# A change to a kernel

A Trainium2 kernel in Tile for eight cores. Each change is traced through the code before it is run; then its result is given, and at the end why.

## The inputs

From the reference program:

~~~python
D_MODEL = 1024
BATCH = 1
SEQ = 1024
DEPTH = 1
ATTN_W = D_MODEL // 2
N_ATTN_HEADS = 8
HEAD_DIM = ATTN_W // N_ATTN_HEADS
POOL_W = D_MODEL - ATTN_W
POOL_WINDOWS = (2, 4, 8, 16)
POOL_C = POOL_W // len(POOL_WINDOWS)
IN_COLS = 3 * ATTN_W + N_ATTN_HEADS + POOL_W
D_FF = 2816
CONV_W = 3
Q_BLOCK = 128
EPS = 1e-6
kernel_name = "hybrid_fox_pool_convffn_adaln"
_drawn_inputs = setup_float32
def setup_float32(seed: int = 0) -> dict:
    key = jax.random.key(0)
    ks = jax.random.split(key, 18)
    f32 = jnp.float32
    nrm = lambda k, shape, s: jax.random.normal(k, shape, f32) * s
    return {
        "x": nrm(ks[0], (BATCH, SEQ, D_MODEL), 1.0),
        "c": nrm(ks[1], (BATCH, D_MODEL), 1.0),
        "mod_w": nrm(ks[2], (DEPTH, D_MODEL, 6 * D_MODEL), 0.5 * D_MODEL ** -0.5),
        "mod_b": nrm(ks[3], (DEPTH, 6 * D_MODEL), 0.02),
        "norm1_g": 1.0 + nrm(ks[4], (DEPTH, D_MODEL), 0.02),
        "norm2_g": 1.0 + nrm(ks[5], (DEPTH, D_MODEL), 0.02),
        "w_in": nrm(ks[6], (DEPTH, D_MODEL, IN_COLS), D_MODEL ** -0.5),
        "b_f": jax.random.uniform(ks[7], (DEPTH, N_ATTN_HEADS), f32, 1.0, 6.0),
        "pool_w": nrm(ks[8], (DEPTH, len(POOL_WINDOWS), POOL_C, POOL_C), POOL_C ** -0.5),
        "pool_scale": 1.0 + nrm(ks[9], (DEPTH, POOL_W), 0.1),
        "w_out": nrm(ks[10], (DEPTH, ATTN_W + POOL_W, D_MODEL), (ATTN_W + POOL_W) ** -0.5),
        "ffn_up": nrm(ks[11], (DEPTH, D_MODEL, 2 * D_FF), D_MODEL ** -0.5),
        "ffn_conv_w": nrm(ks[12], (DEPTH, CONV_W, 2 * D_FF), CONV_W ** -0.5),
        "ffn_conv_b": nrm(ks[13], (DEPTH, 2 * D_FF), 0.02),
        "ffn_down": nrm(ks[14], (DEPTH, D_FF, D_MODEL), D_FF ** -0.5),
        "final_g": 1.0 + nrm(ks[15], (D_MODEL,), 0.02),
    }
def setup_float32(seed=0):
    import zlib
    import numpy as np
    out = dict(_drawn_inputs(seed))
    spreads = {}
    factors = {'norm1_g': 8.0, 'norm2_g': 8.0, 'pool_scale': 3.004, 'ffn_conv_b': 8.0, 'final_g': 2.855}
    for name, (base, spread) in spreads.items():
        noise = np.random.default_rng([zlib.crc32(name.encode()), seed]).standard_normal(out[name].shape)
        drawn = base * np.exp(spread * noise) if base else spread * noise
        out[name] = __import__('jax').numpy.asarray(drawn.astype(out[name].dtype))
    for name, factor in factors.items():
        out[name] = (out[name] * factor).astype(out[name].dtype)
    return out
def setup_inputs():
    return {k: jnp.asarray(v).astype(jnp.bfloat16) for k, v in setup_float32(0).items()}
~~~

## The kernel

This version passes the check below.

~~~python
import numpy as np
import ml_dtypes
from concourse import mybir
import concourse.bass as bass
BF = mybir.dt.bfloat16
F32 = mybir.dt.float32
A = mybir.AluOpType
AF = mybir.ActivationFunctionType
AX = mybir.AxisListType
G8 = [list(range(8))]
ALL = ("core_a", "core_b", "hbm")
NEG = -1.0e30
EPS = 1e-6
FT = ((0, 128), (128, 128), (256, 96))
def input_shard_spec():
    return {
        "w_out": (None, None, "core_a"),
        "ffn_down": (None, None, "core_a"),
        "final_g": ("core_a",),
    }
def _tables():
    k = np.arange(128)
    eye = np.eye(128, dtype=np.float32)
    sb = np.zeros((128, 384), np.float32)
    sb[:, 0:128] = eye
    sb[:, 128:256] = np.where(k[None, :] > k[:, None], NEG, 0.0)
    sb[:, 256:384] = np.where(k[:, None] > k[None, :], NEG, 0.0)
    sf = np.zeros((128, 384), np.float32)
    sf[:, 0:128] = eye
    sf[:, 128:256] = (k[:, None] <= k[None, :])
    sf[:, 256:384] = 1.0
    pb = np.zeros((8, 128, 272), np.float32)
    pf = np.zeros((8, 128, 10), np.float32)
    for r in range(8):
        w = (2, 4, 8, 16)[r // 2]
        d = k[None, :] - k[:, None]
        inside = (d >= 0) & (d < w)
        pb[r, :, 0:128] = inside / float(w) - eye
        pb[r, :, 128:256] = inside / np.minimum(k + 1, w)[None, :] - eye
        d2 = (k[None, :16] + 128) - k[:, None]
        pb[r, :, 256:272] = (d2 < w) / float(w)
        pf[r, :, 0] = 1.0 - r // 4
        pf[r, :, 1] = r // 4
        pf[r, :, 2 + r % 4] = 1.0
        pf[r, :, 6 + r % 4] = 1.0
    return sb.astype(ml_dtypes.bfloat16), sf, pb.astype(ml_dtypes.bfloat16), pf
def kernel(tc, ins, outs):
    nc = tc.nc
    ET = mybir.EngineType
    with tc.manual_schedule(engines={ET.PE, ET.Activation, ET.DVE, ET.SP}):
        _body(tc, ins, outs)
def _body(tc, ins, outs):
    nc = tc.nc
    out = outs[0][0]
    n_sb, n_sf, n_pb, n_pf = _tables()
    t_sb = nc.inline_tensor(n_sb)
    t_sf = nc.inline_tensor(n_sf)
    t_pb = nc.inline_tensor(n_pb)
    t_pf = nc.inline_tensor(n_pf)
    SYNC = mybir.DependencyInfo(mybir.DependencyClass.Sync, mybir.DependencyReason.DATA)
    def after(later, earlier):
        tc.add_manual_dep(later.ins, earlier.ins.name, SYNC, reason="load order")
    x = ins["x"][0]
    mod_w = ins["mod_w"][0].rearrange("(k p) f -> p k f", p=128)
    w_in = ins["w_in"][0].rearrange("(k p) f -> p k f", p=128)
    w_out = ins["w_out"][0]
    up = ins["ffn_up"][0].rearrange("(k p) f -> p k f", p=128)
    dma = nc.sync.dma_start
    V, S, P, TE = nc.vector, nc.scalar, nc.gpsimd, nc.tensor
    from contextlib import ExitStack
    with ExitStack() as st:
        sb = st.enter_context(tc.sbuf_pool(name="sb", bufs=1))
        wk = st.enter_context(tc.sbuf_pool(name="wk", bufs=2))
        ps = st.enter_context(tc.psum_pool(name="ps", bufs=1))
        def mm_bank(shape=(128, 512), dtype=F32):
            return ps.tile(list(shape), dtype, name="mm", tag="mm", bufs=6)
        def T(name, shape, dtype=BF, tag=None):
            return sb.tile(list(shape), dtype, name=name, tag=tag or name)
        xn = T("xn", [128, 8, 1024], tag="b16a")
        xv = x.rearrange("(t p) f -> p t f", p=128)
        vec = T("vec", [29, 128])
        mbv = T("mbv", [2, 128])
        cst = T("cst", [128, 384])
        S.dma_start(out=vec[0:8, :], in_=ins["c"][:, :].rearrange("a (k p) -> (a k) p", p=128))
        S.dma_start(out=xn[:, 0, :], in_=xv[:, 0, :])
        S.preload_act_table_set("natural_log_exp_and_others")
        dma(out=cst[:], in_=t_sb[:, :])
        pid = nc.sync.partition_id()
        mw1 = T("mw1", [128, 8, 256], tag="s4")
        for a in range(2):
            dma(out=mw1[:, 4 * a:4 * a + 4, :], in_=mod_w[:, 4 * a:4 * a + 4, bass.ds(pid * 256, 256)])
        mb = ins["mod_b"][0:1, :]
        dma(out=mbv[:], in_=mb[:, bass.ds(pid * 256, 256)].rearrange("a (k p) -> (a k) p", p=128))
        for t in range(1, 4):
            dma(out=xn[:, t, :], in_=xv[:, t, :])
        dma(out=vec[24:28, :], in_=mb[:, bass.ds(pid * 512 + 2048, 512)].rearrange("a (k p) -> (a k) p", p=128))
        dma(out=vec[8:16, :], in_=ins["norm1_g"][0:1, :].rearrange("a (k p) -> (a k) p", p=128))
        dma(out=vec[16:24, :], in_=ins["norm2_g"][0:1, :].rearrange("a (k p) -> (a k) p", p=128))
        for a in range(2):
            dma(out=vec[28:29, 64 * a:64 * a + 64], in_=ins["pool_scale"][0:1, bass.ds(pid * 64, 64)])
        win = T("win", [128, 8, 257])
        pwt = T("pwt", [128, 64])
        wug = T("wug", [128, 8, 128], tag="s2a")
        bf_b = T("bf_b", [128, 1])
        gate0 = dma(out=win[:, :, 0:64], in_=w_in[:, :, bass.ds(pid * 64, 64)])
        dma(out=win[:, :, 64:128], in_=w_in[:, :, bass.ds(pid * 64 + 512, 64)])
        dma(out=wug[:], in_=w_in[:, :, bass.ds((pid // 2) * 128 + 1544, 128)])
        dma(out=pwt[:], in_=ins["pool_w"][0][bass.ds(pid // 2, 1), :, bass.ds((pid % 2) * 64, 64)].rearrange("a c d -> (a c) d"))
        dma(out=win[:, :, 128:192], in_=w_in[:, :, bass.ds(pid * 64 + 1024, 64)])
        dma(out=win[:, :, 256:257], in_=w_in[:, :, bass.ds(pid + 1536, 1)])
        dma(out=bf_b[:], in_=ins["b_f"][0:1, bass.ds(pid, 1)].to_broadcast([128, 1]))
        cfs = T("cfs", [128, 384], F32)
        dma(out=cfs[:], in_=t_sf[:, :])
        for t in range(4, 8):
            dma(out=xn[:, t, :], in_=xv[:, t, :])
        cpb = T("cpb", [128, 272])
        dma(out=cpb[:], in_=t_pb[bass.ds(pid, 1), :, :].rearrange("a p f -> (a p) f"))
        cpf = T("cpf", [128, 10], F32)
        dma(out=cpf[:], in_=t_pf[bass.ds(pid, 1), :, :].rearrange("a p f -> (a p) f"))
        mw2 = T("mw2", [128, 8, 512], tag="b8")
        for a in range(2):
            dma(out=mw2[:, 4 * a:4 * a + 4, :], in_=mod_w[:, 4 * a:4 * a + 4, bass.ds(pid * 512 + 2048, 512)])
        wc = T("wc", [128, 8, 512])
        dma(out=wc[0:64, :, :], in_=w_out[0:512, :].rearrange("(r p) f -> p r f", p=64))
        dma(out=wc[64:128, :, :], in_=w_out[512:1024, :].rearrange("(r p) f -> p r f", p=64))
        xo = T("xo", [128, 2, 512])
        rbp = pid % 4
        chp = pid // 4
        for h in range(2):
            dma(out=xo[:, h, :], in_=x[bass.ds(rbp * 128 + h * 512, 128), bass.ds(chp * 512, 512)])
        cwn = T("cwn", [8, 352])
        for gv in range(2):
            dma(out=cwn[3 * gv:3 * gv + 3, :], in_=ins["ffn_conv_w"][0][:, bass.ds(pid * 352 + gv * 2816, 352)])
            dma(out=cwn[6 + gv:7 + gv, :], in_=ins["ffn_conv_b"][0:1, bass.ds(pid * 352 + gv * 2816, 352)])
        wup = T("wup", [128, 8, 704])
        for a in range(4):
            for gv in range(2):
                dma(out=wup[:, 2 * a:2 * a + 2, gv * 352:(gv + 1) * 352],
                    in_=up[:, 2 * a:2 * a + 2, bass.ds(pid * 352 + gv * 2816, 352)])
        fgb = T("fgb", [128, 512])
        gate1 = dma(out=fgb[:], in_=ins["final_g"][:].unsqueeze(0).to_broadcast([128, 512]))
        wd = T("wd", [128, 3, 8, 512])
        dv = ins["ffn_down"][0].rearrange("(r c) f -> c r f", c=352)
        for i, (o, m) in enumerate(FT):
            for a in range(4):
                dma(out=wd[0:m, i, 2 * a:2 * a + 2, :], in_=dv[o:o + m, 2 * a:2 * a + 2, :])
        ident, maskS, maskT = cst[:, 0:128], cst[:, 128:256], cst[:, 256:384]
        identf, tri, onesf = cfs[:, 0:128], cfs[:, 128:256], cfs[:, 256:384]
        bandm, band0, bandh = cpb[:, 0:128], cpb[:, 128:256], cpb[:, 256:272]
        sel0, sel1, pmask = cpf[:, 0:1], cpf[:, 1:2], cpf[:, 2:10]
        mixg = [T(f"mixg{h}", [128, 8, 128]) for h in range(2)]
        m2g = T("m2g", [128, 8, 4], F32)
        x1g = [T(f"x1g{h}", [128, 8, 512]) for h in range(2)]
        sqg = [T(f"sqg{h}", [128, 8], F32) for h in range(2)]
        fg = [[T(f"fg{h}{i}", [128, 8, 128]) for i in range(3)] for h in range(2)]
        fsg = [T(f"fsg{h}", [128, 8], F32) for h in range(2)]
        m1g = T("m1g", [128, 8, 2], F32)
        dsts = [m1g, m2g, *mixg, *x1g, *sqg, *fg[0], *fg[1], *fsg]
        block = tc.collective(replica_groups=G8, shared_outs=[d[:] for d in dsts], sems=16)
        cc = block.__enter__()
        s_m1, s_m2, s_mix0, s_mix1, s_x0, s_x1, s_q0, s_q1, s_y0, s_y1, *s_f = cc.sems
        late = {}
        ones_b = T("ones_b", [128, 1])
        P.memset(ones_b[:], 1.0)
        nhalf = T("nhalf", [128, 4], F32)
        P.memset(nhalf[:], -0.5)
        qa = T("qa", [128, 1024])
        ka = T("ka", [128, 1024])
        va = T("va", [128, 8, 130])
        P.memset(qa[64:128, :], 0.0)
        P.memset(ka[64:128, :], 0.0)
        P.memset(qa[64:67, :], 1.0)
        P.memset(ka[96:98, :], 1.0)
        P.memset(va[:, :, 64:65], 1.0)
        def gather(dst, src, sem, pattern="R p f -> S p R f"):
            inc = cc.remote_dma_broadcast_einops(dst, src, remote_sem=sem, repeat=pattern)
            cc.wait_inc(sem, inc, acquire=[dst])
        def a2a(dst, src, sem):
            inc = cc.remote_dma_broadcast_einops(dst, src, remote_sem=sem, rearrange="R p S f -> S p R f")
            cc.wait_inc(sem, inc, acquire=[dst])
        def mean_eps(dst, ssq):
            V.tensor_scalar(out=dst, in0=ssq, scalar1=1.0 / 1024.0, scalar2=EPS, op0=A.mult, op1=A.add)
        ctp = mm_bank([128, 8], BF)
        TE.transpose(ctp[:], vec[0:8, :], ident[0:8, 0:8])
        cs = T("cs", [128, 8], F32)
        V.tensor_copy(out=cs[:], in_=ctp[:])
        ce = T("ce", [128, 8], F32)
        S.activation(out=ce[:], in_=cs[:], func=AF.Exp, scale=-1.0)
        V.tensor_scalar(out=ce[:], in0=ce[:], scalar1=1.0, scalar2=None, op0=A.add)
        V.reciprocal(out=ce[:], in_=ce[:])
        V.tensor_tensor(out=cs[:], in0=cs[:], in1=ce[:], op=A.mult)
        cact = T("cact", [128, 8, 2])
        V.tensor_copy(out=cact[:, :, 0], in_=cs[:])
        V.tensor_tensor(out=cact[:, :, 1], in0=cs[:], in1=cact[:, :, 0], op=A.subtract)
        def matvec(name, w, n, bias):
            p = mm_bank([128, n, 2])
            for i in range(n):
                for k in range(8):
                    TE.matmul(p[:, i, :], w[:, k, i * 128:(i + 1) * 128], cact[:, k, :], start=(k == 0), stop=(k == 7))
            m = T(name, [128, n], F32)
            V.tensor_tensor(out=m[:], in0=p[:, :, 0], in1=bias, op=A.add)
            return m, V.tensor_tensor(out=m[:], in0=m[:], in1=p[:, :, 1], op=A.add)
        vecT = T("vecT", [128, 29], F32)
        xT = T("xT", [128, 8, 1024], tag="b16b")
        ssx = T("ssx", [128, 8], F32)
        rsx = T("rsx", [128, 8], F32)
        rhl = T("rhl", [128, 8, 2])
        rsb = T("rsb", [128, 1024], F32)
        def x_transpose(t):
            tp = mm_bank([128, 1024], BF)
            for k in range(8):
                TE.transpose(tp[:, k * 128:(k + 1) * 128], xn[:, t, k * 128:(k + 1) * 128], ident)
            dst = xT[:, :, t * 128:(t + 1) * 128]
            src = tp[:].rearrange("p (k f) -> p k f", k=8)
            if t % 2:
                V.tensor_copy(out=dst, in_=src)
            else:
                S.copy(out=dst, in_=src)
        def x_gram(t):
            gp = mm_bank([128, 128])
            for k in range(8):
                v = xT[:, k, t * 128:(t + 1) * 128]
                TE.matmul(gp[:], v, v, start=(k == 0), stop=(k == 7))
            junk = wk.tile([128, 128], BF, name="junk")
            V.scalar_tensor_tensor(out=junk[:], in0=gp[:], scalar=1.0, in1=ident, op0=A.mult, op1=A.mult, accum_out=ssx[:, t:t + 1])
        def x_rstd(h):
            b = slice(4 * h, 4 * h + 4)
            mean_eps(rsx[:, b], ssx[:, b])
            S.activation(out=rsx[:, b], in_=rsx[:, b], func=AF.Ln)
            S.activation(out=rsx[:, b], in_=rsx[:, b], func=AF.Exp, scale=-0.5)
            V.tensor_copy(out=rhl[:, b, 0], in_=rsx[:, b])
            V.tensor_tensor(out=rhl[:, b, 1], in0=rsx[:, b], in1=rhl[:, b, 0], op=A.subtract)
        def x_rbc(h):
            rp = mm_bank()
            for j in range(4):
                for c in range(2):
                    TE.matmul(rp[:, j * 128:(j + 1) * 128], rhl[:, 4 * h + j, c:c + 1].to_broadcast([128, 128]), ident, start=(c == 0), stop=(c == 1))
            S.copy(out=rsb[:, h * 512:(h + 1) * 512], in_=rp[:])
        wuT = T("wuT", [128, 8, 128], tag="s2b")
        def pool_weights():
            tp = mm_bank([128, 1024], BF)
            for k in range(8):
                TE.transpose(tp[:, k * 128:(k + 1) * 128], wug[:, k, :], ident)
            S.copy(out=wuT[:].rearrange("p k f -> p (k f)"), in_=tp[:])
            up_ = mm_bank([128, 8, 64])
            for k in range(8):
                TE.matmul(up_[:, k, :], wuT[:, k, :], pwt[:], start=True, stop=True)
            V.tensor_copy(out=win[:, :, 192:256], in_=up_[:])
        a1 = T("a1", [128, 8], F32)
        sh1 = T("sh1", [128, 8])
        bqk = T("bqk", [128, 1], F32)
        bq8 = T("bq8", [64, 1], F32)
        bvu = T("bvu", [128, 129], F32)
        def scale_qk():
            bqp = mm_bank([128, 1])
            for k in range(8):
                TE.matmul(bqp[:], win[:, k, 0:128], sh1[:, k:k + 1], start=(k == 0), stop=(k == 7))
            V.tensor_copy(out=bqk[:], in_=bqp[:])
            V.tensor_scalar(out=bq8[:], in0=bqk[0:64, :], scalar1=0.125, scalar2=None, op0=A.mult)
            for k in range(8):
                if k % 2:
                    S.mul(out=win[:, k, 0:128], in_=win[:, k, 0:128], mul=a1[:, k:k + 1])
                else:
                    V.tensor_scalar(out=win[:, k, 0:128], in0=win[:, k, 0:128], scalar1=a1[:, k:k + 1], scalar2=None, op0=A.mult)
        def scale_vuf():
            bvp = mm_bank([128, 129])
            for k in range(8):
                TE.matmul(bvp[:], sh1[:, k:k + 1].to_broadcast([128, 128]), win[:, k, 128:257], start=(k == 0), stop=(k == 7))
            V.tensor_copy(out=bvu[:], in_=bvp[:])
            V.tensor_tensor(out=bvu[:, 128:129], in0=bvu[:, 128:129], in1=bf_b[:], op=A.add)
            for k in range(8):
                if k % 2:
                    S.mul(out=win[:, k, 128:257], in_=win[:, k, 128:257], mul=a1[:, k:k + 1])
                else:
                    V.tensor_scalar(out=win[:, k, 128:257], in0=win[:, k, 128:257], scalar1=a1[:, k:k + 1], scalar2=None, op0=A.mult)
        zf = T("zf", [128, 8], F32)
        lf = T("lf", [128, 8], F32)
        fs = T("fs", [128, 8, 3])
        def project_qk(h):
            tok = slice(h * 512, (h + 1) * 512)
            qp = mm_bank()
            for k in range(8):
                TE.matmul(qp[:], win[:, k, 0:128], xT[:, k, tok], start=(k == 0), stop=(k == 7))
            qt = wk.tile([128, 512], F32, name="qt", bufs=1)
            V.tensor_tensor(out=qt[:], in0=qp[:], in1=rsb[:, tok], op=A.mult)
            S.activation(out=qa[0:64, tok], in_=qt[0:64, :], func=AF.Identity, bias=bq8[:], scale=0.125)
            V.tensor_scalar(out=ka[0:64, tok], in0=qt[64:128, :], scalar1=bqk[64:128, :], scalar2=None, op0=A.add)
        def project_vuf(t):
            vp = mm_bank([128, 129])
            for k in range(8):
                TE.matmul(vp[:], xT[:, k, t * 128:(t + 1) * 128], win[:, k, 128:257], start=(k == 0), stop=(k == 7))
            V.scalar_tensor_tensor(out=zf[:, t:t + 1], in0=vp[:, 128:129], scalar=rsx[:, t:t + 1], in1=bvu[:, 128:129], op0=A.mult, op1=A.add)
            V.scalar_tensor_tensor(out=va[:, t, :].rearrange("p (a f) -> p a f", a=2)[:, :, 0:64],
                                   in0=vp[:, 0:128].rearrange("p (a f) -> p a f", a=2), scalar=rsx[:, t:t + 1],
                                   in1=bvu[:, 0:128].rearrange("p (a f) -> p a f", a=2), op0=A.mult, op1=A.add)
        def forget_a(h):
            b = slice(4 * h, 4 * h + 4)
            mn = wk.tile([128, 4], F32, name="mn")
            V.tensor_scalar(out=mn[:], in0=zf[:, b], scalar1=0.0, scalar2=None, op0=A.min)
            na = wk.tile([128, 4], F32, name="na")
            V.scalar_tensor_tensor(out=na[:], in0=mn[:], scalar=2.0, in1=zf[:, b], op0=A.mult, op1=A.subtract)
            S.activation(out=na[:], in_=na[:], func=AF.Exp)
            S.activation(out=na[:], in_=na[:], func=AF.Ln, bias=1.0)
            V.tensor_tensor(out=lf[:, b], in0=mn[:], in1=na[:], op=A.subtract)
        def forget_b(h):
            b = slice(4 * h, 4 * h + 4)
            fp = mm_bank([128, 4])
            TE.matmul(fp[:], tri, lf[:, b], start=True, stop=False)
            for t in range(4 * h + 3):
                o = max(0, t + 1 - 4 * h)
                TE.matmul(fp[:, o:4], onesf, lf[:, t:t + 1].to_broadcast([128, 4 - o]), start=False, stop=(t == 4 * h + 2))
            nf = wk.tile([128, 4], F32, name="nf")
            V.tensor_scalar(out=fs[:, b, 0], in0=fp[:], scalar1=-1.0, scalar2=None, op0=A.mult)
            V.scalar_tensor_tensor(out=nf[:], in0=fp[:], scalar=-1.0, in1=fs[:, b, 0], op0=A.mult, op1=A.subtract)
            V.tensor_copy(out=fs[:, b, 1], in_=nf[:])
            V.tensor_tensor(out=fs[:, b, 2], in0=nf[:], in1=fs[:, b, 1], op=A.subtract)
        def forget_c(h):
            tp = mm_bank()
            for j in range(4):
                TE.matmul(tp[64:67, j * 128:(j + 1) * 128], fs[:, 4 * h + j, :], ident, start=True, stop=True)
            S.copy(out=ka[64:67, h * 512:(h + 1) * 512], in_=tp[64:67, :])
        mix = [T(f"mix{h}", [128, 2, 512]) for h in range(2)]
        mneg = T("mneg", [128, 2, 8], F32)
        mhl = T("mhl", [128, 8, 2])
        pTs = [None, None]
        def pool_part(h):
            pp = mm_bank()
            for j in range(4):
                t = 4 * h + j
                TE.matmul(pp[64:128, j * 128:(j + 1) * 128], va[:, t, 65:129], band0 if t == 0 else bandm, start=True, stop=(t == 0))
                if t > 0:
                    TE.matmul(pp[64:128, j * 128:j * 128 + 16], va[:, t - 1, 65:129], bandh, start=False, stop=True)
            S.activation(out=mix[h][64:128, 0, :], in_=pp[64:128, :], func=AF.Identity, bias=0.0, scale=vecT[64:128, 28:29])
            P.tensor_copy(out=mix[h][64:128, 1, :], in_=mix[h][64:128, 0, :])
        def s_rows(i):
            n = (i + 1) * 128
            for c, c0 in enumerate(range(0, n, 512)):
                c1 = min(n, c0 + 512)
                sn = mm_bank()
                TE.matmul(sn[:, 0:c1 - c0], qa[0:67, i * 128:(i + 1) * 128], ka[0:67, c0:c1], start=True, stop=c1 != n)
                if c1 == n:
                    TE.matmul(sn[:, i * 128 - c0:n - c0], ident, maskS, start=False, stop=True)
                V.tensor_reduce(out=mneg[:, c, i:i + 1], in_=sn[:, 0:c1 - c0], axis=AX.X, op=A.max, negate=True)
        def s_max(h):
            hb = slice(4 * h, 4 * h + 4)
            if h:
                V.tensor_tensor(out=mneg[:, 0, hb], in0=mneg[:, 0, hb], in1=mneg[:, 1, hb], op=A.min)
            V.tensor_copy(out=mhl[:, hb, 0], in_=mneg[:, 0, hb])
            V.tensor_tensor(out=mhl[:, hb, 1], in0=mneg[:, 0, hb], in1=mhl[:, hb, 0], op=A.subtract)
        def s_max_t(h):
            tp = mm_bank()
            for j in range(4):
                TE.matmul(tp[96:98, j * 128:(j + 1) * 128], mhl[:, 4 * h + j, :], ident, start=True, stop=True)
            V.tensor_copy(out=qa[96:98, h * 512:(h + 1) * 512], in_=tp[96:98, :])
        def s_cols(h, j):
            if pTs[h] is None:
                pTs[h] = T(f"pT{h}", [128, 4 * h + 4, 512], tag=("pT0", "b8")[h])
            lo = max(j - 4 * h, 0) * 128
            sp = ps.tile([128, 512], F32, name="sp", tag="sp", bufs=2)
            TE.matmul(sp[:, lo:512], ka[0:98, j * 128:(j + 1) * 128], qa[0:98, h * 512 + lo:(h + 1) * 512], start=True, stop=(j < 4 * h))
            if j >= 4 * h:
                TE.matmul(sp[:, lo:lo + 128], ident, maskT, start=False, stop=True)
            S.activation(out=pTs[h][:, j, lo:512], in_=sp[:, lo:512], func=AF.Exp)
        def attn_out(h):
            pv = mm_bank([128, 4, 65])
            for qi in range(4):
                for j in range(4 * h + qi + 1):
                    TE.matmul(pv[:, qi, :], pTs[h][:, j, qi * 128:(qi + 1) * 128], va[:, j, 0:65], start=(j == 0), stop=(j == 4 * h + qi))
            rc = wk.tile([128, 4, 1], F32, name="rc")
            V.reciprocal(out=rc[:], in_=pv[:, :, 64:65])
            at = wk.tile([128, 4, 64], BF, name="at")
            V.tensor_tensor(out=at[:], in0=pv[:, :, 0:64], in1=rc[:].to_broadcast([128, 4, 64]), op=A.mult)
            return at
        def attn_mix(h, at):
            tp2 = mm_bank([64, 512], BF)
            for qi in range(4):
                TE.transpose(tp2[:, qi * 128:(qi + 1) * 128], at[:, qi, :], ident)
            V.tensor_copy(out=mix[h][0:64, 0, :], in_=tp2[:])
            S.copy(out=mix[h][0:64, 1, :], in_=tp2[:])
            a2a(mixg[h][:], mix[h][:].rearrange("p c (r f) -> p (c r) f", r=4), (s_mix0, s_mix1)[h])
        m2v = m2g[:].rearrange("p r i -> p (r i)")
        g1 = T("g1", [128, 4], F32)
        g2 = T("g2", [128, 4], F32)
        a2o = T("a2o", [128, 4], F32)
        a2 = T("a2", [128, 8], F32)
        sh2 = T("sh2", [128, 8])
        def pick(t, lo, hi):
            V.tensor_scalar(out=t[:], in0=lo, scalar1=sel0, scalar2=None, op0=A.mult)
            V.scalar_tensor_tensor(out=t[:], in0=hi, scalar=sel1, in1=t[:], op0=A.mult, op1=A.add)
        def mod2():
            pick(g1, m2v[:, 0:4], m2v[:, 4:8])
            V.scalar_tensor_tensor(out=a2[:], in0=m2v[:, 16:24], scalar=1.0, in1=vecT[:, 16:24], op0=A.add, op1=A.mult)
            pick(a2o, a2[:, 0:4], a2[:, 4:8])
            pick(g2, m2v[:, 24:28], m2v[:, 28:32])
            V.tensor_copy(out=sh2[:], in_=m2v[:, 8:16])
        def mod2_g2b():
            gp = mm_bank()
            g2b = late["g2b"] = T("g2b", [128, 512], F32, tag="s2a")
            for ct in range(4):
                TE.matmul(gp[:, ct * 128:(ct + 1) * 128], g2[:, ct:ct + 1].to_broadcast([128, 128]), identf, start=True, stop=True)
            S.copy(out=g2b[:], in_=gp[:])
        def x_own():
            xoT = late["xoT"] = T("xoT", [128, 2, 4, 128], tag="s2b")
            for h in range(2):
                tp = mm_bank([128, 4, 128], BF)
                for ct in range(4):
                    TE.transpose(tp[:, ct, :], xo[:, h, ct * 128:(ct + 1) * 128], ident)
                S.copy(out=xoT[:, h, :, :], in_=tp[:])
        x1n = T("x1n", [128, 2, 512], F32, tag="s4")
        x1fs = [None, None]
        def mix_out(h):
            x1f = x1fs[h] = wk.tile([128, 4, 128], F32, name="x1f", bufs=2)
            x1b = wk.tile([128, 4, 128], BF, name="x1b", bufs=2)
            sq = wk.tile([128, 4, 128], BF, name="sq", bufs=2)
            for ct in range(4):
                op = mm_bank([128, 128])
                for r in range(8):
                    TE.matmul(op[:], wc[:, r, ct * 128:(ct + 1) * 128], mixg[h][:, r, :], start=(r == 0), stop=(r == 7))
                V.scalar_tensor_tensor(out=x1f[:, ct, :], in0=op[:], scalar=g1[:, ct:ct + 1], in1=late["xoT"][:, h, ct, :], op0=A.mult, op1=A.add)
                w = V.tensor_scalar(out=x1b[:, ct, :], in0=x1f[:, ct, :], scalar1=a2o[:, ct:ct + 1], scalar2=None, op0=A.mult)
                S.activation(out=sq[:, ct, :], in_=x1f[:, ct, :], func=AF.Square)
            gather(x1g[h][:], x1b[:].rearrange("p c f -> p (c f)"), (s_x0, s_x1)[h])
            sqp = mm_bank([128, 1])
            for ct in range(4):
                TE.matmul(sqp[:], sq[:, ct, :], ones_b[:], start=(ct == 0), stop=(ct == 3))
            sqs = wk.tile([128, 1], F32, name="sqs")
            V.tensor_copy(out=sqs[:], in_=sqp[:])
            gather(sqg[h][:].unsqueeze(2), sqs[:], (s_q0, s_q1)[h])
            return w
        def x1_nat(h):
            tp = mm_bank()
            for ct in range(4):
                TE.transpose(tp[:, ct * 128:(ct + 1) * 128], x1fs[h][:, ct, :], identf)
            S.copy(out=x1n[:, h, :], in_=tp[:])
        def ktile(h, k):
            return x1g[h][:].rearrange("p (c r) (t f) -> p c t r f", c=2, t=4)[:, k // 4, k % 4]
        def norm2(h):
            s4 = wk.tile([128, 4], F32, name="s4")
            V.tensor_tensor(out=s4[:], in0=sqg[h][:, 0:4], in1=sqg[h][:, 4:8], op=A.add)
            mean_eps(s4[:], s4[:])
            rb16 = wk.tile([128, 4], BF, name="rb16")
            if h == 0:
                S.activation(out=s4[:], in_=s4[:], func=AF.Ln)
                S.activation(out=rb16[:], in_=s4[:], func=AF.Exp, scale=-0.5)
            else:
                P.tensor_tensor(out=s4[:], in0=s4[:], in1=nhalf[:], op=A.pow)
                V.tensor_copy(out=rb16[:], in_=s4[:])
            rp = mm_bank()
            for b in range(4):
                TE.matmul(rp[:, b * 128:(b + 1) * 128], rb16[:, b:b + 1].to_broadcast([128, 128]), ident, start=True, stop=True)
            rs = wk.tile([128, 512], BF, name="rs")
            S.copy(out=rs[:], in_=rp[:])
            for k in range(8):
                src = ktile(h, k)
                V.tensor_tensor(out=src, in0=src, in1=rs[:].rearrange("p (r f) -> p r f", r=4), op=A.mult)
        cwf = T("cwf", [128, 3, 8], F32)
        nb = T("nb", [128, 3, 2], F32)
        cbb = T("cbb", [128, 3, 2], F32)
        at_ = T("a", [128, 3, 2, 1026])
        def ffn_consts():
            cp = mm_bank([128, 3, 8], BF)
            bp = mm_bank([128, 3, 2])
            for i, (o, m) in enumerate(FT):
                TE.transpose(cp[0:m, i, :], cwn[:, o:o + m], ident[0:8, 0:8])
            for i, (o, m) in enumerate(FT):
                for gv in range(2):
                    for k in range(8):
                        TE.matmul(bp[0:m, i, gv:gv + 1], wup[:, k, gv * 352 + o:gv * 352 + o + m], sh2[:, k:k + 1], start=(k == 0), stop=(k == 7))
            for sl, m in ((slice(0, 2), 128), (slice(2, 3), 96)):
                n = sl.stop - sl.start
                V.tensor_copy(out=cwf[0:m, sl, :], in_=cp[0:m, sl, :])
                V.tensor_scalar(out=nb[0:m, sl, :], in0=bp[0:m, sl, :], scalar1=-1.0, scalar2=None, op0=A.mult)
                V.tensor_reduce(out=cbb[0:m, sl, :], in_=cwf[0:m, sl, 0:6].rearrange("p i (g j) -> p i g j", g=2), axis=AX.X, op=A.add)
                V.tensor_tensor(out=cbb[0:m, sl, :], in0=cbb[0:m, sl, :], in1=bp[0:m, sl, :], op=A.mult)
                V.tensor_tensor(out=cbb[0:m, sl, :], in0=cbb[0:m, sl, :], in1=cwf[0:m, sl, 6:8], op=A.add)
                V.tensor_copy(out=at_[0:m, sl, :, 0:2], in_=nb[0:m, sl, :].unsqueeze(3).to_broadcast([m, n, 2, 2]))
        def ffn_up(h, i):
            o, m = FT[i]
            cv = []
            for gv in range(2):
                p = mm_bank()
                for k in range(8):
                    TE.matmul(p[0:m, :], wup[:, k, gv * 352 + o:gv * 352 + o + m], ktile(h, k), start=(k == 0), stop=(k == 7))
                a = at_[:, i, gv, :]
                s = 2 + h * 512
                S.copy(out=a[0:m, s:s + 512], in_=p[0:m, :])
                t0 = wk.tile([128, 512], BF, name="t0")
                S.activation(out=t0[0:m, :], in_=p[0:m, :], func=AF.Identity, bias=cbb[0:m, i, gv:gv + 1], scale=cwf[0:m, i, 3 * gv + 2:3 * gv + 3])
                t1 = wk.tile([128, 512], BF, name="t1")
                V.scalar_tensor_tensor(out=t1[0:m, :], in0=a[0:m, s - 1:s + 511], scalar=cwf[0:m, i, 3 * gv + 1:3 * gv + 2], in1=t0[0:m, :], op0=A.mult, op1=A.add)
                t2 = wk.tile([128, 512], BF, name=f"t2{gv}")
                V.scalar_tensor_tensor(out=t2[0:m, :], in0=a[0:m, s - 2:s + 510], scalar=cwf[0:m, i, 3 * gv:3 * gv + 1], in1=t1[0:m, :], op0=A.mult, op1=A.add)
                cv.append(t2)
            th = wk.tile([128, 512], BF, name="th")
            S.activation(out=th[0:m, :], in_=cv[0][0:m, :], func=AF.Silu)
            at = wk.tile([128, 2, 512], BF, name="act", bufs=3)
            V.tensor_tensor(out=at[0:m, 0, :], in0=th[0:m, :], in1=cv[1][0:m, :], op=A.mult)
            P.tensor_copy(out=at[0:m, 1, :], in_=at[0:m, 0, :])
            a2a(fg[h][i][0:m], at[0:m].rearrange("p c (r f) -> p (c r) f", r=4), s_f[3 * h + i])
        ygt = T("yg", [128, 2, 8, 512], tag="b16a")
        yg = [ygt[:, h] for h in range(2)]
        x2s = [None, None]
        def ffn_down(h):
            p = mm_bank()
            n = 0
            for i, (o, m) in enumerate(FT):
                for r in range(8):
                    TE.matmul(p[:], fg[h][i][0:m, r, :], wd[0:m, i, r, :], start=(n == 0), stop=(n == 23))
                    n += 1
            x2 = x2s[h] = wk.tile([128, 512], F32, name="x2", bufs=2)
            V.tensor_tensor(out=x2[:], in0=p[:], in1=late["g2b"][:], op=A.mult)
            V.tensor_tensor(out=x2[:], in0=x2[:], in1=x1n[:, h, :], op=A.add)
            ss = wk.tile([128, 1], F32, name="ss")
            junk = wk.tile([128, 512], BF, name="junk2")
            S.activation(out=junk[:], in_=x2[:], func=AF.Square, accum_out=ss[:])
            gather(fsg[h][:].unsqueeze(2), ss[:], (s_y0, s_y1)[h])
        def final(h):
            pm = wk.tile([128, 8], F32, name="pm")
            rs = wk.tile([128, 1], F32, name="rsf")
            V.tensor_tensor(out=pm[:], in0=fsg[h][:], in1=pmask, op=A.mult)
            V.tensor_reduce(out=rs[:], in_=pm[:], axis=AX.X, op=A.add)
            mean_eps(rs[:], rs[:])
            P.tensor_tensor(out=rs[:], in0=rs[:], in1=nhalf[:, 0:1], op=A.pow)
            yo = wk.tile([128, 512], BF, name="yo", bufs=2)
            V.scalar_tensor_tensor(out=yo[:], in0=x2s[h][:], scalar=rs[:], in1=fgb[:], op0=A.mult, op1=A.mult)
            with tc.collective(replica_groups=G8, shared_outs=[yg[h]], sems=1, stream=f"y{h}") as cy:
                inc = cy.remote_dma_broadcast_einops(yg[h], yo[:], remote_sem=cy.sems[0], repeat="R p f -> S p R f")
                cy.wait_inc(cy.sems[0], inc, acquire=[yg[h]])
            for ch in range(2):
                ov = out[h * 512:(h + 1) * 512, ch * 512:(ch + 1) * 512].rearrange("(r p) f -> p r f", p=128)
                dma(out=ov, in_=yg[h][:, 4 * ch:4 * ch + 4, :])
        x_transpose(0)
        btp = mm_bank([128, 2], BF)
        TE.transpose(btp[:], mbv[:], ident[0:2, 0:2])
        mbT = T("mbT", [128, 2], F32)
        V.tensor_copy(out=mbT[:], in_=btp[:])
        m1, m1w = matvec("m1", mw1, 2, mbT[:])
        after(gate0, m1w)
        gather(m1g[:], m1[:], s_m1)
        x_gram(0)
        x_transpose(1)
        x_transpose(2)
        x_gram(1)
        vtp = mm_bank([128, 29], BF)
        TE.transpose(vtp[:], vec[:, :], ident[0:29, 0:29])
        V.tensor_copy(out=vecT[:], in_=vtp[:])
        x_transpose(3)
        x_gram(2)
        m1v = m1g[:].rearrange("p r i -> p (r i)")
        V.scalar_tensor_tensor(out=a1[:], in0=m1v[:, 8:16], scalar=1.0, in1=vecT[:, 8:16], op0=A.add, op1=A.mult)
        V.tensor_copy(out=sh1[:], in_=m1v[:, 0:8])
        x_gram(3)
        x_rstd(0)
        scale_qk()
        x_rbc(0)
        project_qk(0)
        pool_weights()
        scale_vuf()
        for t in range(4):
            project_vuf(t)
        forget_a(0)
        x_transpose(4)
        forget_b(0)
        x_transpose(5)
        x_gram(4)
        forget_c(0)
        x_transpose(6)
        x_gram(5)
        for i in range(4):
            s_rows(i)
        x_transpose(7)
        x_gram(6)
        s_max(0)
        x_gram(7)
        x_rstd(1)
        s_max_t(0)
        x_rbc(1)
        for j in range(4):
            s_cols(0, j)
        project_qk(1)
        pool_part(0)
        at0 = attn_out(0)
        attn_mix(0, at0)
        for t in range(4, 8):
            project_vuf(t)
        forget_a(1)
        m2, m2w = matvec("m2", mw2, 4, vecT[:, 24:28])
        gather(m2g[:], m2[:], s_m2)
        forget_b(1)
        x_own()
        forget_c(1)
        for i in range(4, 8):
            s_rows(i)
        mod2()
        s_max(1)
        pool_part(1)
        mix_out(0)
        s_max_t(1)
        for j in range(8):
            s_cols(1, j)
        ffn_consts()
        at1 = attn_out(1)
        attn_mix(1, at1)
        norm2(0)
        S.preload_act_table_set("silu_and_others")
        x1_nat(0)
        ffn_up(0, 0)
        mix_out(1)
        after(gate1, cc.last_trigger)
        mod2_g2b()
        ffn_up(0, 1)
        x1_nat(1)
        ffn_up(0, 2)
        norm2(1)
        ffn_up(1, 0)
        ffn_up(1, 1)
        ffn_up(1, 2)
        ffn_down(0)
        ffn_down(1)
        block.__exit__(None, None, None)
        final(0)
        final(1)
~~~

## The check

Each version is built for the chip and then run in the instruction-level simulator with its race detector on. The run must end, and the outputs must be finite and agree with the reference within bounds. A version can fail by a data race, a semaphore race, a deadlock, NaN or inf, wrong values, a read of memory that it has not written, or a refusal by the build. The simulator fills memory that was never written with NaN and refuses most reads of bytes that still belong to an earlier tile. Tile gives a tile its slot at its first write; tiles of one tag take their slots in the order in which the code first writes them, while other ready work may be reordered; a deadlock over slots is found when the kernel is built. The race detector takes semaphore waits and drains, with what follows from them, as order. Queue order serves between TensorE's matmuls and transposes, except in the row-tile case below; on another engine it does not order a compute instruction's write after an earlier compute instruction's read, whatever the distance. It also counts as data races, when nothing orders them, two engines on one PSUM bank and 32-partition quadrant, reads included; two matmuls from different row tiles of one tiling mode into one bank and quadrant; and two Pool instructions in which different Q7 cores both read or both write the same 16 partitions, the cores being counted from each operand's start partition. A wait on an engine's compute instruction covers its earlier compute instructions. Most reads of SBUF or PSUM bytes last written under another tensor's name are refused, padding included.

## Change 1, to the kernel above

~~~diff
--- before.py
+++ after.py
@@ -2,6 +2,7 @@
 import ml_dtypes
 from concourse import mybir
 import concourse.bass as bass
+from concourse.replica_groups import get_cc_xor_peer_info
 BF = mybir.dt.bfloat16
 F32 = mybir.dt.float32
 A = mybir.AluOpType
@@ -47,7 +48,7 @@
 def kernel(tc, ins, outs):
     nc = tc.nc
     ET = mybir.EngineType
-    with tc.manual_schedule(engines={ET.PE, ET.Activation, ET.DVE, ET.SP}):
+    with tc.manual_schedule(engines={ET.PE, ET.Activation, ET.DVE, ET.SP, ET.Pool}):
         _body(tc, ins, outs)
 def _body(tc, ins, outs):
     nc = tc.nc
@@ -91,7 +92,12 @@
             dma(out=mw1[:, 4 * a:4 * a + 4, :], in_=mod_w[:, 4 * a:4 * a + 4, bass.ds(pid * 256, 256)])
         mb = ins["mod_b"][0:1, :]
         dma(out=mbv[:], in_=mb[:, bass.ds(pid * 256, 256)].rearrange("a (k p) -> (a k) p", p=128))
-        for t in range(1, 4):
+        pwt = T("pwt", [128, 64])
+        wug = T("wug", [128, 8, 128], tag="s2a")
+        dma(out=xn[:, 1, :], in_=xv[:, 1, :])
+        dma(out=wug[:], in_=w_in[:, :, bass.ds((pid // 2) * 128 + 1544, 128)])
+        dma(out=pwt[:], in_=ins["pool_w"][0][bass.ds(pid // 2, 1), :, bass.ds((pid % 2) * 64, 64)].rearrange("a c d -> (a c) d"))
+        for t in range(2, 4):
             dma(out=xn[:, t, :], in_=xv[:, t, :])
         dma(out=vec[24:28, :], in_=mb[:, bass.ds(pid * 512 + 2048, 512)].rearrange("a (k p) -> (a k) p", p=128))
         dma(out=vec[8:16, :], in_=ins["norm1_g"][0:1, :].rearrange("a (k p) -> (a k) p", p=128))
@@ -99,13 +105,9 @@
         for a in range(2):
             dma(out=vec[28:29, 64 * a:64 * a + 64], in_=ins["pool_scale"][0:1, bass.ds(pid * 64, 64)])
         win = T("win", [128, 8, 257])
-        pwt = T("pwt", [128, 64])
-        wug = T("wug", [128, 8, 128], tag="s2a")
         bf_b = T("bf_b", [128, 1])
         gate0 = dma(out=win[:, :, 0:64], in_=w_in[:, :, bass.ds(pid * 64, 64)])
         dma(out=win[:, :, 64:128], in_=w_in[:, :, bass.ds(pid * 64 + 512, 64)])
-        dma(out=wug[:], in_=w_in[:, :, bass.ds((pid // 2) * 128 + 1544, 128)])
-        dma(out=pwt[:], in_=ins["pool_w"][0][bass.ds(pid // 2, 1), :, bass.ds((pid % 2) * 64, 64)].rearrange("a c d -> (a c) d"))
         dma(out=win[:, :, 128:192], in_=w_in[:, :, bass.ds(pid * 64 + 1024, 64)])
         dma(out=win[:, :, 256:257], in_=w_in[:, :, bass.ds(pid + 1536, 1)])
         dma(out=bf_b[:], in_=ins["b_f"][0:1, bass.ds(pid, 1)].to_broadcast([128, 1]))
@@ -121,8 +123,8 @@
         for a in range(2):
             dma(out=mw2[:, 4 * a:4 * a + 4, :], in_=mod_w[:, 4 * a:4 * a + 4, bass.ds(pid * 512 + 2048, 512)])
         wc = T("wc", [128, 8, 512])
-        dma(out=wc[0:64, :, :], in_=w_out[0:512, :].rearrange("(r p) f -> p r f", p=64))
-        dma(out=wc[64:128, :, :], in_=w_out[512:1024, :].rearrange("(r p) f -> p r f", p=64))
+        for a in range(2):
+            dma(out=wc[64 * a:64 * a + 64, :, :], in_=w_out[512 * a:512 * a + 512, :].rearrange("(r p) f -> p r f", p=64))
         xo = T("xo", [128, 2, 512])
         rbp = pid % 4
         chp = pid // 4
@@ -153,15 +155,18 @@
         x1g = [T(f"x1g{h}", [128, 8, 512]) for h in range(2)]
         sqg = [T(f"sqg{h}", [128, 8], F32) for h in range(2)]
         fg = [[T(f"fg{h}{i}", [128, 8, 128]) for i in range(3)] for h in range(2)]
-        fsg = [T(f"fsg{h}", [128, 8], F32) for h in range(2)]
         m1g = T("m1g", [128, 8, 2], F32)
-        dsts = [m1g, m2g, *mixg, *x1g, *sqg, *fg[0], *fg[1], *fsg]
+        ygt = T("yg", [128, 2, 8, 257], F32, tag="yg")
+        yg = [ygt[:, h] for h in range(2)]
+        dsts = [ygt, m1g, m2g, *mixg, *x1g, *sqg, *fg[0], *fg[1]]
         block = tc.collective(replica_groups=G8, shared_outs=[d[:] for d in dsts], sems=16)
         cc = block.__enter__()
         s_m1, s_m2, s_mix0, s_mix1, s_x0, s_x1, s_q0, s_q1, s_y0, s_y1, *s_f = cc.sems
         late = {}
         ones_b = T("ones_b", [128, 1])
-        P.memset(ones_b[:], 1.0)
+        V.memset(ones_b[:], 1.0)
+        zz = T("zz", [128, 512])
+        V.memset(zz[:], 0.0)
         nhalf = T("nhalf", [128, 4], F32)
         P.memset(nhalf[:], -0.5)
         qa = T("qa", [128, 1024])
@@ -180,6 +185,11 @@
             cc.wait_inc(sem, inc, acquire=[dst])
         def mean_eps(dst, ssq):
             V.tensor_scalar(out=dst, in0=ssq, scalar1=1.0 / 1024.0, scalar2=EPS, op0=A.mult, op1=A.add)
+        def warm(n):
+            for _ in range(n):
+                wp = mm_bank()
+                TE.matmul(wp[:], zz[:, 0:128], zz[:], start=True, stop=True)
+        warm(3)
         ctp = mm_bank([128, 8], BF)
         TE.transpose(ctp[:], vec[0:8, :], ident[0:8, 0:8])
         cs = T("cs", [128, 8], F32)
@@ -242,6 +252,7 @@
             for k in range(8):
                 TE.transpose(tp[:, k * 128:(k + 1) * 128], wug[:, k, :], ident)
             S.copy(out=wuT[:].rearrange("p k f -> p (k f)"), in_=tp[:])
+        def pool_weights_b():
             up_ = mm_bank([128, 8, 64])
             for k in range(8):
                 TE.matmul(up_[:, k, :], wuT[:, k, :], pwt[:], start=True, stop=True)
@@ -456,8 +467,8 @@
         cwf = T("cwf", [128, 3, 8], F32)
         nb = T("nb", [128, 3, 2], F32)
         cbb = T("cbb", [128, 3, 2], F32)
-        at_ = T("a", [128, 3, 2, 1026])
         def ffn_consts():
+            at_ = late["a"] = T("a", [128, 3, 2, 1026], tag="b16b")
             cp = mm_bank([128, 3, 8], BF)
             bp = mm_bank([128, 3, 2])
             for i, (o, m) in enumerate(FT):
@@ -474,32 +485,37 @@
                 V.tensor_tensor(out=cbb[0:m, sl, :], in0=cbb[0:m, sl, :], in1=bp[0:m, sl, :], op=A.mult)
                 V.tensor_tensor(out=cbb[0:m, sl, :], in0=cbb[0:m, sl, :], in1=cwf[0:m, sl, 6:8], op=A.add)
                 V.tensor_copy(out=at_[0:m, sl, :, 0:2], in_=nb[0:m, sl, :].unsqueeze(3).to_broadcast([m, n, 2, 2]))
-        def ffn_up(h, i):
+        cvs = {}
+        def up_mm(h, i, gv):
             o, m = FT[i]
-            cv = []
-            for gv in range(2):
-                p = mm_bank()
-                for k in range(8):
-                    TE.matmul(p[0:m, :], wup[:, k, gv * 352 + o:gv * 352 + o + m], ktile(h, k), start=(k == 0), stop=(k == 7))
-                a = at_[:, i, gv, :]
-                s = 2 + h * 512
-                S.copy(out=a[0:m, s:s + 512], in_=p[0:m, :])
-                t0 = wk.tile([128, 512], BF, name="t0")
-                S.activation(out=t0[0:m, :], in_=p[0:m, :], func=AF.Identity, bias=cbb[0:m, i, gv:gv + 1], scale=cwf[0:m, i, 3 * gv + 2:3 * gv + 3])
-                t1 = wk.tile([128, 512], BF, name="t1")
-                V.scalar_tensor_tensor(out=t1[0:m, :], in0=a[0:m, s - 1:s + 511], scalar=cwf[0:m, i, 3 * gv + 1:3 * gv + 2], in1=t0[0:m, :], op0=A.mult, op1=A.add)
-                t2 = wk.tile([128, 512], BF, name=f"t2{gv}")
-                V.scalar_tensor_tensor(out=t2[0:m, :], in0=a[0:m, s - 2:s + 510], scalar=cwf[0:m, i, 3 * gv:3 * gv + 1], in1=t1[0:m, :], op0=A.mult, op1=A.add)
-                cv.append(t2)
+            p = mm_bank()
+            for k in range(8):
+                TE.matmul(p[0:m, :], wup[:, k, gv * 352 + o:gv * 352 + o + m], ktile(h, k), start=(k == 0), stop=(k == 7))
+            return p
+        def up_conv(h, i, gv, p):
+            o, m = FT[i]
+            a = late["a"][:, i, gv, :]
+            s = 2 + h * 512
+            S.copy(out=a[0:m, s:s + 512], in_=p[0:m, :])
+            t0 = wk.tile([128, 512], BF, name="t0")
+            S.activation(out=t0[0:m, :], in_=p[0:m, :], func=AF.Identity, bias=cbb[0:m, i, gv:gv + 1], scale=cwf[0:m, i, 3 * gv + 2:3 * gv + 3])
+            t1 = wk.tile([128, 512], BF, name="t1")
+            V.scalar_tensor_tensor(out=t1[0:m, :], in0=a[0:m, s - 1:s + 511], scalar=cwf[0:m, i, 3 * gv + 1:3 * gv + 2], in1=t0[0:m, :], op0=A.mult, op1=A.add)
+            t2 = wk.tile([128, 512], BF, name=f"t2{gv}")
+            V.scalar_tensor_tensor(out=t2[0:m, :], in0=a[0:m, s - 2:s + 510], scalar=cwf[0:m, i, 3 * gv:3 * gv + 1], in1=t1[0:m, :], op0=A.mult, op1=A.add)
+            cvs[gv] = t2
+        def up_act(h, i):
+            o, m = FT[i]
             th = wk.tile([128, 512], BF, name="th")
-            S.activation(out=th[0:m, :], in_=cv[0][0:m, :], func=AF.Silu)
+            S.activation(out=th[0:m, :], in_=cvs[0][0:m, :], func=AF.Silu)
             at = wk.tile([128, 2, 512], BF, name="act", bufs=3)
-            V.tensor_tensor(out=at[0:m, 0, :], in0=th[0:m, :], in1=cv[1][0:m, :], op=A.mult)
+            V.tensor_tensor(out=at[0:m, 0, :], in0=th[0:m, :], in1=cvs[1][0:m, :], op=A.mult)
             P.tensor_copy(out=at[0:m, 1, :], in_=at[0:m, 0, :])
             a2a(fg[h][i][0:m], at[0:m].rearrange("p c (r f) -> p (c r) f", r=4), s_f[3 * h + i])
-        ygt = T("yg", [128, 2, 8, 512], tag="b16a")
-        yg = [ygt[:, h] for h in range(2)]
-        x2s = [None, None]
+        def ffn_up(h, i):
+            for gv in range(2):
+                up_conv(h, i, gv, up_mm(h, i, gv))
+            up_act(h, i)
         def ffn_down(h):
             p = mm_bank()
             n = 0
@@ -507,29 +523,42 @@
                 for r in range(8):
                     TE.matmul(p[:], fg[h][i][0:m, r, :], wd[0:m, i, r, :], start=(n == 0), stop=(n == 23))
                     n += 1
-            x2 = x2s[h] = wk.tile([128, 512], F32, name="x2", bufs=2)
+            x2 = wk.tile([128, 512], F32, name="x2", bufs=1)
             V.tensor_tensor(out=x2[:], in0=p[:], in1=late["g2b"][:], op=A.mult)
             V.tensor_tensor(out=x2[:], in0=x2[:], in1=x1n[:, h, :], op=A.add)
-            ss = wk.tile([128, 1], F32, name="ss")
+            yo = wk.tile([128, 257], F32, name="yo", bufs=2)
             junk = wk.tile([128, 512], BF, name="junk2")
-            S.activation(out=junk[:], in_=x2[:], func=AF.Square, accum_out=ss[:])
-            gather(fsg[h][:].unsqueeze(2), ss[:], (s_y0, s_y1)[h])
+            S.activation(out=junk[:], in_=x2[:], func=AF.Square, accum_out=yo[:, 256:257])
+            V.tensor_tensor(out=yo[:, 0:256].bitcast(BF), in0=x2[:], in1=fgb[:], op=A.mult)
+            to_root(h, yo)
+        def to_root(h, yo):
+            arrivals = {}
+            for arm in tc.SwitchCoreId([mybir.EngineType.Pool], n=512):
+                rank = arm.logical % 8
+                root = arm.logical - rank
+                if root not in arrivals:
+                    arrivals[root] = sum(get_cc_xor_peer_info(root + r, r, node_id_4=arm.node_id_4).peer_dma_mask.bit_count() for r in range(8))
+                to = get_cc_xor_peer_info(arm.logical, rank, node_id_4=arm.node_id_4)
+                cc.remote_dma(yg[h][:, rank, :], yo[:], remote_sem=(s_y0, s_y1)[h], pid=to.peer_pid, routing_id=to.peer_routing_id, dma_engine_mask=to.peer_dma_mask)
+                if rank == 0:
+                    cc.wait_inc((s_y0, s_y1)[h], arrivals[root], acquire=[yg[h]])
         def final(h):
-            pm = wk.tile([128, 8], F32, name="pm")
-            rs = wk.tile([128, 1], F32, name="rsf")
-            V.tensor_tensor(out=pm[:], in0=fsg[h][:], in1=pmask, op=A.mult)
-            V.tensor_reduce(out=rs[:], in_=pm[:], axis=AX.X, op=A.add)
+            rs = wk.tile([128, 4], F32, name="rsf")
+            V.tensor_tensor(out=rs[:], in0=yg[h][:, 0:4, 256], in1=yg[h][:, 4:8, 256], op=A.add)
             mean_eps(rs[:], rs[:])
-            P.tensor_tensor(out=rs[:], in0=rs[:], in1=nhalf[:, 0:1], op=A.pow)
-            yo = wk.tile([128, 512], BF, name="yo", bufs=2)
-            V.scalar_tensor_tensor(out=yo[:], in0=x2s[h][:], scalar=rs[:], in1=fgb[:], op0=A.mult, op1=A.mult)
-            with tc.collective(replica_groups=G8, shared_outs=[yg[h]], sems=1, stream=f"y{h}") as cy:
-                inc = cy.remote_dma_broadcast_einops(yg[h], yo[:], remote_sem=cy.sems[0], repeat="R p f -> S p R f")
-                cy.wait_inc(cy.sems[0], inc, acquire=[yg[h]])
-            for ch in range(2):
-                ov = out[h * 512:(h + 1) * 512, ch * 512:(ch + 1) * 512].rearrange("(r p) f -> p r f", p=128)
-                dma(out=ov, in_=yg[h][:, 4 * ch:4 * ch + 4, :])
+            S.activation(out=rs[:], in_=rs[:], func=AF.Ln)
+            S.activation(out=rs[:], in_=rs[:], func=AF.Exp, scale=-0.5)
+            for r in (0, 4, 1, 5, 2, 6, 3, 7):
+                y = yg[h][:, r, 0:256].bitcast(BF)
+                o = late["o"][:, h, r, :]
+                if r in (4, 6, 7):
+                    S.mul(out=o, in_=y, mul=rs[:, r % 4:r % 4 + 1])
+                else:
+                    V.tensor_scalar(out=o, in0=y, scalar1=rs[:, r % 4:r % 4 + 1], scalar2=None, op0=A.mult)
+                t = h * 512 + (r % 4) * 128
+                dma(out=out[t:t + 128, (r // 4) * 512:(r // 4) * 512 + 512], in_=o)
         x_transpose(0)
+        warm(3)
         btp = mm_bank([128, 2], BF)
         TE.transpose(btp[:], mbv[:], ident[0:2, 0:2])
         mbT = T("mbT", [128, 2], F32)
@@ -539,22 +568,23 @@
         gather(m1g[:], m1[:], s_m1)
         x_gram(0)
         x_transpose(1)
+        pool_weights()
+        x_gram(1)
         x_transpose(2)
-        x_gram(1)
+        pool_weights_b()
         vtp = mm_bank([128, 29], BF)
         TE.transpose(vtp[:], vec[:, :], ident[0:29, 0:29])
         V.tensor_copy(out=vecT[:], in_=vtp[:])
+        x_gram(2)
         x_transpose(3)
-        x_gram(2)
         m1v = m1g[:].rearrange("p r i -> p (r i)")
         V.scalar_tensor_tensor(out=a1[:], in0=m1v[:, 8:16], scalar=1.0, in1=vecT[:, 8:16], op0=A.add, op1=A.mult)
         V.tensor_copy(out=sh1[:], in_=m1v[:, 0:8])
         x_gram(3)
         x_rstd(0)
+        x_rbc(0)
         scale_qk()
-        x_rbc(0)
         project_qk(0)
-        pool_weights()
         scale_vuf()
         for t in range(4):
             project_vuf(t)
@@ -578,45 +608,54 @@
         for j in range(4):
             s_cols(0, j)
         project_qk(1)
+        m2, m2w = matvec("m2", mw2, 4, vecT[:, 24:28])
+        gather(m2g[:], m2[:], s_m2)
         pool_part(0)
         at0 = attn_out(0)
+        project_vuf(4)
+        project_vuf(5)
         attn_mix(0, at0)
-        for t in range(4, 8):
-            project_vuf(t)
+        project_vuf(6)
+        project_vuf(7)
         forget_a(1)
-        m2, m2w = matvec("m2", mw2, 4, vecT[:, 24:28])
-        gather(m2g[:], m2[:], s_m2)
+        x_own()
+        mod2()
         forget_b(1)
-        x_own()
+        mod2_g2b()
         forget_c(1)
+        mix_out(0)
         for i in range(4, 8):
             s_rows(i)
-        mod2()
         s_max(1)
         pool_part(1)
-        mix_out(0)
+        ffn_consts()
         s_max_t(1)
-        for j in range(8):
+        for j in range(4):
             s_cols(1, j)
-        ffn_consts()
+        norm2(0)
+        for j in range(4, 8):
+            s_cols(1, j)
+        S.preload_act_table_set("silu_and_others")
         at1 = attn_out(1)
+        x1_nat(0)
         attn_mix(1, at1)
-        norm2(0)
-        S.preload_act_table_set("silu_and_others")
-        x1_nat(0)
         ffn_up(0, 0)
         mix_out(1)
         after(gate1, cc.last_trigger)
-        mod2_g2b()
         ffn_up(0, 1)
+        p = up_mm(0, 2, 0)
         x1_nat(1)
-        ffn_up(0, 2)
         norm2(1)
+        up_conv(0, 2, 0, p)
+        up_conv(0, 2, 1, up_mm(0, 2, 1))
+        up_act(0, 2)
         ffn_up(1, 0)
         ffn_up(1, 1)
         ffn_up(1, 2)
+        S.preload_act_table_set("natural_log_exp_and_others")
+        late["o"] = T("o", [128, 2, 8, 512], tag="b16a")
         ffn_down(0)
+        final(0)
         ffn_down(1)
+        final(1)
         block.__exit__(None, None, None)
-        final(0)
-        final(1)
~~~

### Trace

1. The diff, in order.
 - The import adds `get_cc_xor_peer_info`, and Pool joins the manually ordered engines.
 - `pwt`/`wug` loads move ahead of `gate0`; the `wc` loads become a loop.
 - `fsg` goes. `ygt` becomes F32 [128,2,8,257] under its own tag and enters `dsts`.
 - `ones_b` moves to Vector; `zz` and `warm` are new.
 - `pool_weights` is split.
 - `at_` takes tag `b16b`; `ffn_up` is split into three.
 - `ffn_down` packs `yo` (256 words of bf16 pairs plus one sum), and `to_root` sends it with `s_y0`/`s_y1`.
 - `final` scales on arrival into `o` (tag `b16a`).
 - The schedule is reordered.

2. Pool in program order: can a trigger wait for something behind it? The order is m1, m2, `pool_part(0)`'s copy, mix0, `mix_out(0)`'s x0/q0, `pool_part(1)`'s copy, mix1, the (0,0) act copy and send, then x1/q1. Each send's inputs come only from earlier sends. Even if a `wait_inc` held Pool, every core has sent before it waits. No cycle appears.

3. SP order: `after(gate0, m1w)` holds SP until m1 is formed. Now `pool_weights()` precedes the scaling, so does it need a gated load? `wug` and `pwt` are issued before `gate0`, so no. `gate1` holds `fgb` and `wd` behind `mix_out(1)`'s trigger. That trigger needs `wup`, `wc` and `xo`, all issued earlier, and `fgb`/`wd` are read only in `ffn_down`. This closes.

4. `win`: `pool_weights_b` writes columns 192:256; the loads write 0:192 and 256:257. `scale_vuf` reads 128:257 afterwards. All 257 columns are written, once each, before scaling.

5. `warm`: `zz` is memset on Vector over [128,512] before the matmuls. N=512 F32 fills one 2 KiB bank. The banks rotate: warm 0-2, `ctp` 3, `x_transpose(0)` 4, warm 5,0,1, `btp` 2. Is reuse of bank 2 ordered, with no reader between? Both writers are TensorE, and the Trainium skill's PSUM page says matmuls complete in program order. The full-array matmul and the two-row transpose are not different row tiles of one tiling mode.

6. Tag reuse.
 - `b16b`: `at_` is 3·2·1026·2 = 12312 bytes in xT's 16384. xT's last reader, `project_vuf(7)`, is written before `ffn_consts`.
 - `b16a`: `o` is 2·8·512·2 = 16384, after `x_transpose(7)`.
 - `b8`: mw2 is read by `matvec("m2")` before `s_cols(1,0)` first writes pT1.
 - `s2a`: `g2b` follows wug's transposes. `s2b`: `xoT` follows `pool_weights_b`.
 - `at_` reads: for h=0, columns 0:2 come from `ffn_consts` and 2:514 from `S.copy`; h=1 reads from 512, also written.

7. Space in bytes per partition. The large `sb` items are xn 16384, xT 16384, wd 24576, yg 16448, x1g 16384, fg 12288, wup 11264, mw2 8192 and wc 8192. All `sb` tiles together come to 174940. In `wk`:
 - junk 512, qt 2048, `at` 1024, small statistics about 216;
 - x1f 4096, x1b 2048, sq 2048;
 - rs, t0, t1, t20, t21, th 2048 each;
 - act 6144, x2 2048, yo 2056, junk2 2048.

 These sum to 36576. The total is 211516, and rounding each tile up to 32 bytes adds about 740, giving 212256. The usable amount is about 212,800, so roughly 550 bytes remain. It fits, narrowly; the single `x2` buffer helps.

8. PSUM banks in the split FFN: `p = up_mm(0, 2, 0)` is held while `x1_nat(1)` and `norm2(1)` take one bank each. Three of six are live, so nothing blocks. `up_conv` then drains `p` in order on ScalarE.

9. `yo` operands: the Square activation writes `yo[:, 256:257]`, and Vector writes `yo[:, 0:256].bitcast(BF)` from F32 and bf16 [128,512]. All 257 words are written before the send, and all are in SBUF. Two `yo` buffers cover both h. `x2` with one buffer makes h=1 wait for h=0's readers, which do not depend on h=1.

10. Arrival at the root: rank r sends to logical XOR rank, which is `root`, into slot `rank`. Root waits on `arrivals[root]`, the summed mask bits of eight sends, on a semaphore used once per h. Rank 0 also sends to itself before waiting. Nothing else counts on `s_y0`, so no foreign increment meets the wait. `yg` has its own tag and is in `dsts`, so no earlier tile's data can be overwritten by an early remote send. The increment produced per mask is not in the printed lines.

11. Numbers: slots r and r+4 hold the two column halves of token block r%4. `yg[h][:, 0:4, 256] + yg[h][:, 4:8, 256]` therefore gives the full sum of squares. The output rows use r%4 and the columns r//4, matching `rbp` and `chp`. `mean_eps` then Ln/Exp at -0.5 gives the reciprocal root; the set holding both is preloaded after the last Silu. The extra bf16 rounding of x2·g is small.

12. Non-root cores: `if rank == 0` limits the wait, and every send goes to `root`, yet `final(h)` runs on all eight cores. On ranks 1-7 no printed line fills `yg`, so their outputs would be scaled from never-written bytes. Does that fail? Each core writes its own `out`. Which cores' outputs and reads are examined is not in the printed lines. The design treats rank 0's copy as the result, and no non-root value flows back to the root. This remains the open risk, and would show as NaN or an unwritten read.

13. Orders near the end: `final(0)` stands before `ffn_down(1)` on Vector and ScalarE. The root waits for others' first-half sends, which never need the root's `ffn_down(1)` or what stands behind it. Non-roots wait for nothing there. No cycle.

14. Weighing: scheduling, tags, banks, space and arithmetic close. The riskiest new access is the read of `yg[h]` in `final`. On the root it is closed by `cc.wait_inc((s_y0, s_y1)[h], arrivals[root], acquire=[yg[h]])`; on the other seven cores nothing printed closes it, and failure depends on their result being examined. The forecast is a pass, with that reservation.

Verdict before the run: it passes the check (chance of passing: 64 in 100).

### Result

The version read memory that it had not written, or went out of bounds.

~~~text
concourse.bass_interp.WorkerFailure: Worker process crashed during simulation: 3 (exit code 1), 4 (exit code 1), 7 (exit code 1)
Worker 3 raised RuntimeError: Attempt to read data for sbuf tensor yg_204 (id: 39) accessed memory that's uninitialized
(The other workers' errors are in this exception's `raised`, and on stderr.)
~~~

## Trying a fix

Step 12 found this fault. Workers 3, 4 and 7 died; worker 3's message names `yg_204`, the tile that `to_root` fills only where `arm.logical - rank` points. `final(h)` reads it everywhere, so the packed `yo` must reach every core, each with its own declared wait.

~~~diff
--- before.py
+++ after.py
@@ -531,16 +531,5 @@
             S.activation(out=junk[:], in_=x2[:], func=AF.Square, accum_out=yo[:, 256:257])
             V.tensor_tensor(out=yo[:, 0:256].bitcast(BF), in0=x2[:], in1=fgb[:], op=A.mult)
-            to_root(h, yo)
-        def to_root(h, yo):
-            arrivals = {}
-            for arm in tc.SwitchCoreId([mybir.EngineType.Pool], n=512):
-                rank = arm.logical % 8
-                root = arm.logical - rank
-                if root not in arrivals:
-                    arrivals[root] = sum(get_cc_xor_peer_info(root + r, r, node_id_4=arm.node_id_4).peer_dma_mask.bit_count() for r in range(8))
-                to = get_cc_xor_peer_info(arm.logical, rank, node_id_4=arm.node_id_4)
-                cc.remote_dma(yg[h][:, rank, :], yo[:], remote_sem=(s_y0, s_y1)[h], pid=to.peer_pid, routing_id=to.peer_routing_id, dma_engine_mask=to.peer_dma_mask)
-                if rank == 0:
-                    cc.wait_inc((s_y0, s_y1)[h], arrivals[root], acquire=[yg[h]])
+            gather(yg[h], yo[:], (s_y0, s_y1)[h])
         def final(h):
             rs = wk.tile([128, 4], F32, name="rsf")
~~~

`gather` pushes the [128,257] `yo` into its sender's slot on all eight cores. Each receiver counts 16 on `s_y0` or `s_y1`, and `acquire=[yg[h]]` orders the reads in `final`. No tile is added, so the space total stays. Every core sends half h before its `final(h)` waits, so no cycle arises. The odd row of 257 words is new to this broadcast, and a later fault hidden by the crash remains possible; both weigh little. Chance of passing: 84 in 100.

The patched version passed the check.

The run confirms that the unwritten read of `yg` is gone and that the 257-word row goes through `gather`; the patched version was not run on a chip. The patch cures the fault and gives up the send to one core; packing and scaling on arrival stay. "must reach every core" goes beyond the message, which asks only that no core read unwritten `yg`. `get_cc_xor_peer_info` is still imported, now unused.

## Why change 1 failed

Most reads of unwritten memory are refused; the rule is the check's and excepts no core. Before the change, `repeat="R p f -> S p R f"` filled `yg` on all eight. `wait_inc` executes nothing, and the join pads the other arms' count to the root's, so ranks 1 to 7 are not held back from the read. Nothing that they compute from their own `yg` goes to the root, so on a chip the root's result would likely be untouched (not run).

The trace in hindsight. Step 12 reached the place, then set it aside because "Which cores' outputs and reads are examined is not in the printed lines", and step 14 forecast a pass. That mixed two questions. Which core's output is compared matters for wrong values, but an unwritten read that the simulator refuses stops the run on whichever core makes it. The check lists such a read as a failure by itself, and `final(0)` stands outside the `SwitchCoreId` arms, so the failure could be foretold. The run of the patched version does not settle whose output is compared, since every core now receives all eight slots.

Step 13's "Non-roots wait for nothing there" is inexact: reads after the join wait for the largest count, which padding meets on those cores. No cycle follows. Step 10 closes only the root's reads.

To carry over. When a broadcast becomes a send to one core, check every later read of the destination on the cores that no longer receive: if such a core runs that code, some line must write those bytes there first.
